# A change to a kernel

A Trainium2 kernel in raw Bass. Each change is traced through the code before it is run; then its result is given, and at the end why.

## The inputs

From the reference program:

~~~python
D_MODEL = 2048
BATCH = 1
SEQ = 256
DEPTH = 1
EPS = 1e-6
CHUNK = 128
A_GROUPS = 8
A_WIDTH = 1024
A_GROUP_DIM = A_WIDTH // A_GROUPS
B_WIDTH = 1024
SHORT_CONV = 3
ATTN_HEADS = 8
ATTN_HEAD_DIM = 128
C_WIDTH = ATTN_HEADS * ATTN_HEAD_DIM
IDX_HEADS = 16
IDX_HEAD_DIM = 64
TOPK_MAX = 256
Q_BLOCK = 128
NUM_BUCKETS = 32
MAX_DISTANCE = 128
NEG_INF = -1e30
SECTION_SIZES = (
    A_WIDTH, A_WIDTH, A_WIDTH,
    B_WIDTH, B_WIDTH, B_WIDTH, B_WIDTH,
    C_WIDTH, C_WIDTH, C_WIDTH, C_WIDTH,
    IDX_HEADS * IDX_HEAD_DIM, IDX_HEAD_DIM, IDX_HEADS,
    D_MODEL, D_MODEL, D_MODEL,
)
IN_COLS = 18512
kernel_name = "hybrid_gated_sgu_shortconv_dsa"
_drawn_inputs = setup_inputs
def setup_inputs(seed: int = 0) -> dict:
    key = jax.random.key(seed)
    ks = jax.random.split(key, 14)
    f32 = jnp.float32
    nrm = lambda k, shape, s: jax.random.normal(k, shape, f32) * s
    return {
        "x": nrm(ks[0], (BATCH, SEQ, D_MODEL), 1.0),
        "norm_g": 1.0 + nrm(ks[1], (DEPTH, D_MODEL), 0.02),
        "w_in": nrm(ks[2], (DEPTH, D_MODEL, IN_COLS), D_MODEL ** -0.5),
        "a_ws": nrm(ks[3], (DEPTH, A_GROUPS, CHUNK, CHUNK), CHUNK ** -0.5),
        "a_b": 1.0 + nrm(ks[4], (DEPTH, A_GROUPS, CHUNK), 0.1),
        "b_conv": nrm(ks[5], (DEPTH, SHORT_CONV, B_WIDTH), SHORT_CONV ** -0.5),
        "p_a": nrm(ks[6], (DEPTH, A_WIDTH, D_MODEL), A_WIDTH ** -0.5),
        "p_b": nrm(ks[7], (DEPTH, B_WIDTH, D_MODEL), B_WIDTH ** -0.5),
        "p_c": nrm(ks[8], (DEPTH, C_WIDTH, D_MODEL), C_WIDTH ** -0.5),
        "w_o": nrm(ks[9], (DEPTH, D_MODEL, D_MODEL), D_MODEL ** -0.5),
        "rel_bias": nrm(ks[10], (NUM_BUCKETS, ATTN_HEADS), 0.5),
        "final_g": 1.0 + nrm(ks[11], (D_MODEL,), 0.02),
    }
def setup_inputs(seed=0):
    import zlib
    import numpy as np
    out = dict(_drawn_inputs(seed))
    spreads = {}
    factors = {'norm_g': 3.01, 'final_g': 8.444, 'a_b': 5.079, 'rel_bias': 4.338}
    for name, (base, spread) in spreads.items():
        noise = np.random.default_rng([zlib.crc32(name.encode()), seed]).standard_normal(out[name].shape)
        drawn = base * np.exp(spread * noise) if base else spread * noise
        out[name] = __import__('jax').numpy.asarray(drawn.astype(out[name].dtype))
    for name, factor in factors.items():
        out[name] = (out[name] * factor).astype(out[name].dtype)
    return out
~~~

## The kernel

This version passes the check below. Parts that the changes do not touch are left out, as marked.

~~~python
from contextlib import ExitStack
import concourse.bass as bass
from concourse import mybir
F32 = mybir.dt.float32
F32R = mybir.dt.float32r
ACT = mybir.ActivationFunctionType
ALU = mybir.AluOpType
AX_X = mybir.AxisListType.X
P = 128
SEQ = 256
D = 2048
T = SEQ // P
KD = D // P
WIDTH = 1024
KW = WIDTH // P
HEADS = 8
IDX_HEADS = 16
IDX_DIM = 64
TOPK = 64
BUCKETS = 32
MAX_DISTANCE = 128
TAPS = 3
TURN = 32
QUARTERS = P // TURN
SKEW = 3 * P
EPS = 1e-6
NEG = -1e30
TAKEN = -3e38
# ... lines 29 to 35 stand in the diff
SUB = KD // KS
SUBP = KW // KS
A_U, A_V, A_Z = 0, 1024, 2048
B_G, B_C, B_X, B_Z = 3072, 4096, 5120, 6144
# ... lines 40 to 48 stand in the diff
PHASE4 = [(B_X, 4)]
PHASE5 = [(A_Z, 2), (A_U, 4), (G_B + 2 * N, 2)]
PHASE6 = [(G_C, 4), (G_A, 4)]
PHASE7 = [(G_B, 2)]
SUB1 = 0
SUB2 = SUB1 + 5 * SUB
SUB3 = SUB2 + 8 * SUB
SUB4 = SUB3 + 2 * SUB
SUB5 = SUB4 + 4 * SUB
SUB6 = SUB5 + 8 * SUB
# ... lines 59 to 78 stand in the diff
    with ExitStack() as ctx:
        def sb(name, shape, dt=F32):
            return ctx.enter_context(nc.sbuf_tensor(name, shape, dt))
        def sem(name):
            return ctx.enter_context(nc.semaphore(name))
# ... lines 84 to 91 stand in the diff
        yh = sb("yh", [P, 3 * KW, SEQ], F32R)
        yl = sb("yl", [P, 3 * KW, SEQ], F32R)
        keep = sb("keep", [P, T, KEEP * N])
        ws_t = sb("ws_t", [P, KW, P])
        ident = sb("ident", [P, P])
        flip_s = sb("flip_s", [P, P])
        iw = sb("iw", [P, T, IDX_HEADS])
        ab_t = sb("ab_t", [P, KW])
        conv_t = sb("conv_t", [P, TAPS, KW])
        stats = sb("stats", [P, 48])
        psum = ctx.enter_context(nc.psum_tensor("psum", [P, 8, N], F32))
        acc = [psum[:, t] for t in range(T)]
        bank = [psum[:, 2 + i] for i in range(6)]
# ... lines 105 to 107 left out
        def chunk(buf, slot, t):
            return buf[:, t, bass.ds(slot * N, N)]
        def block(buf, slot, i):
            return buf[:, :, bass.ds(slot * N + i * P, P)]
        def blk(ap):
            return ap.rearrange("p (a c) -> p a c", c=P)
        def blocks(ap):
            return ap.rearrange("p t (j b) -> p t j b", b=TURN)
        def turned(ap):
            return ap.rearrange("p (t j b) -> p t j b", j=QUARTERS, b=TURN)
        def mirrored(ap):
            return turned(ap)[:, :, :, ::-1]
        def merged_pair(j, i):
            first = (GA + j) * N + 2 * i * P
            return keep[:, :, first:first + 2 * P].rearrange("p t (k c) -> p k t c", c=P)
        def x_start(k):
            j, i = k // KS, k % KS
            first = (KD if j == 0 else 0) + (i * START // KS if j < FINE else i * SEQ)
            return start_s[j][:, first:first + SEQ]
        def w_start(k):
            j, i = k // KS, k % KS
            if j < FINE:
                first = (KD if j == 0 else 0) + i * START // KS + SEQ
                return start_s[j][:, first:first + N]
# ... lines 132 to 139 stand in the diff
            return first + k, keep[:, :, slot * N + k * P:slot * N + (k + 2) * P].rearrange("p t (k c) -> p k t c", c=P)
        x_s = section(keep, 4, 4)
        squared = keep[:, 0, 8 * N:16 * N]
        start_all = early.rearrange("p t c -> p (t c)")
        start_s = [keep[:, 1, 8 * N:8 * N + KD + START]] + [start_all[:, (j - 1) * START:j * START] for j in range(1, SUB)]
        g_t = start_s[0][:, 0:KD]
# ... lines 146 to 148 left out
        onehot = early[0:BUCKETS, 0, 2560:2560 + SKEW]
        rel = early[0:BUCKETS, 0, 3072:3072 + HEADS]
        table = early[0:HEADS, 0, 3584:3584 + SKEW]
        ik_n = keep[:, :, 7 * N:7 * N + IDX_DIM]
        iw_n = keep[:, :, 7 * N + IDX_DIM:7 * N + IDX_DIM + IDX_HEADS]
        bias = keep[:, 0, 8 * N:12 * N].rearrange("p (h s) -> p h s", h=HEADS)
# ... lines 155 to 166 stand in the diff
        qk_t = blk(qk_x)
        logit = keep[:, 1, 14 * N:14 * N + 384]
        prob = keep[:, 1, 15 * N:15 * N + 384]
# ... lines 170 to 172 left out
        nmax, rowsum, rrow = stats[:, 16:18], stats[:, 18:20], stats[:, 20:22]
# ... lines 174 to 176 left out
        conv_y = early[:, 0, 3 * N + SEQ:4 * N]
# ... lines 178 to 181 left out
        x_o = section(keep, 2, 4)
        fg_all = keep[:, 0, 10 * N:14 * N]
# ... lines 184 to 190 stand in the diff
        raw_loaded = [sem(f"raw_loaded{s}") for s in range(RING)]
        high_split = sem("high_split")
        low_split = sem("low_split")
        first_high, first_low, first_x = sem("first_high"), sem("first_low"), sem("first_x")
        sub_used = sem("sub_used")
        tile0_done = sem("tile0_done")
# ... lines 197 to 209 stand in the diff
        silu_ready, gate_step = sem("silu_ready"), sem("gate_step")
        qk_turned, qk_landed, logit_done = sem("qk_turned"), sem("qk_landed"), sem("logit_done")
        soft_step, prob_ready, prob_turned, prob_landed = sem("soft_step"), sem("prob_ready"), sem("prob_turned"), sem("prob_landed")
        pv_done, yc_step = sem("pv_done"), sem("yc_step")
# ... lines 214 to 220 stand in the diff
        wsg_ready, mix_done, ya_ready = sem("wsg_ready"), sem("mix_done"), sem("ya_ready")
        yh_ready, yl_ready = sem("yh_ready"), sem("yl_ready")
# ... lines 223 to 227 left out
        xf_ready, inv_ready, stored = sem("xf_ready"), sem("inv_ready"), sem("stored")
# ... lines 229 to 233 left out
        def _(sp):
# ... lines 235 to 237 left out
            def load(n, slot, k0, weights, col, width=N, fresh=False):
                if not fresh:
                    sp.wait_ge(low_split, n - RING + 1)
                sp.dma_start(raw[:, slot, 0:KS * width].rearrange("p (k c) -> p k c", k=KS),
                             weights[:, k0:k0 + KS, bass.ds(col, width)]).then_inc(raw_loaded[slot], 16)
            for g in range(FINE):
                for k in range(KS):
                    there = slice(0 if g == k == 0 else KD + (KS * g + k) * START // KS, KD + (KS * g + k + 1) * START // KS)
                    base = 0 if g == 0 else KD + g * START
                    sp.dma_start(start_s[g][:, there.start - base:there.stop - base], started[:, there]).then_inc(start_loaded[KS * g + k], 16)
# ... lines 248 to 260 stand in the diff
                    for g in range(SUB):
                        load(first + SUB * c + g, (SUB1 + g) % RING, KS * g, w_in_v, col + N * c)
                first += SUB * count
            with sp.Fori(0, 4) as j:
# ... lines 265 to 278 left out
            for i in range(2):
                half = slice(i * WIDTH, (i + 1) * WIDTH)
                sp.wait_ge(y_ready[i], 2)
                sp.dma_start(out_v[:, 0, half], y_out[:, 0, half]).then_inc(stored, 16)
# ... lines 283 to 288 left out
        def _(pool):
# ... lines 290 to 301 left out
            pool.wait_ge(small_loaded, 16 * 6)
            pool.affine_select(out=ws_t[:], in_=ws_t[:], compare_op=ALU.is_ge, fill=0.0, base=0,
                               pattern=[[0, KW], [1, P]], channel_multiplier=-1).then_inc(ws_masked, 1)
            pool.wait_ge(table_ready, 1)
            pool.dma_start(table_dram, table).then_inc(table_stored, 16)
            pool.wait_ge(table_stored, 16)
            for i in range(QUARTERS):
                pool.dma_start(bias[i * TURN:(i + 1) * TURN],
                               bass.AP(table_dram.tensor, P - TURN - i * TURN, [[1, TURN], [SKEW, HEADS], [1, SEQ]])).then_inc(bias_loaded, 16)
            def spill(src, away, spilled):
                count = src.shape[1] // P
                for i in range(QUARTERS):
                    pool.dma_start(bass.AP(away.tensor, i * TURN, [[P, TURN], [TURN * P, count * QUARTERS], [1, TURN]]),
                                   src[i * TURN:(i + 1) * TURN].rearrange("a (j b) -> a j b", b=TURN)).then_inc(spilled, 16)
            def fetch(dst, away, landed):
                count = dst.shape[1] // P
                pool.dma_start(blk(dst), bass.AP(away.tensor, 0, [[P, P], [P * P, count], [1, P]])).then_inc(landed, 16)
            def spill_branch(src, away, spilled, t):
                count = src.shape[2] // P
                for i in range(QUARTERS):
                    pool.dma_start(bass.AP(away.tensor, t * KW * P * P + i * TURN, [[P, TURN], [TURN * P, count * QUARTERS], [1, TURN]]),
                                   src[i * TURN:(i + 1) * TURN, t].rearrange("a (j b) -> a j b", b=TURN)).then_inc(spilled, 16)
            def fetch_branch(dst, away, landed):
# ... lines 325 to 337 stand in the diff
                for i in range(QUARTERS):
                    here = ap[i * TURN:(i + 1) * TURN]
                    if count + i >= 1:
                        pool.wait_ge(done, count + i)
                    pool.affine_select(out=here, in_=here, compare_op=ALU.is_ge, fill=NEG, base=(i + 1) * TURN - 1,
# ... lines 343 to 349 stand in the diff
            pool.wait_ge(bias_loaded, 16 * QUARTERS)
            for h in range(HEADS):
                pool.tensor_tensor(bias_m[:, h, 0:P], bias[:, h, P:SEQ], mask[:, 0:P], ALU.add).then_inc(bias_masked, 1)
                pool.tensor_tensor(bias_m[:, h, P:], bias[:, h], mask[:, P:], ALU.add).then_inc(bias_masked, 1)
            def fetch_probs(v):
                pool.wait_ge(prob_spilled, 64 * v + 64)
# ... lines 356 to 361 left out
            for v in range(HEADS):
# ... lines 363 to 366 left out
                pool.wait_ge(qk_spilled, 64 * v + 64)
# ... lines 368 to 413 left out
        def _(act):
# ... lines 415 to 423 left out
            act.wait_ge(const_ready, 1)
            act.activation(one_root, one, ACT.Sqrt)
            act.wait_ge(start_loaded[0], 16)
            def high_x(k):
                act.wait_ge(start_loaded[piece_of(k)], 16)
                act.activation(hh[:, k], x_start(k), ACT.Copy, scale=g_t[:, k:k + 1]).then_inc(hh_ready, 1)
            for k in range(FINE * KS):
                g, i = k // KS, k % KS
                half = slice(i * N, (i + 1) * N)
                act.wait_ge(start_loaded[k], 16)
                act.copy(wh[:, g, half], w_start(k)).then_inc(high_split if i else first_high, 1)
                if k + 1 < FINE * KS:
                    high_x(k + 1)
            for j in range(FINE, SUB):
                for k in range(KS * j, KS * j + KS):
                    high_x(k)
                if j >= RING:
                    act.wait_ge(sub_used, j + 1 - RING)
                act.copy(wh[:, j % RING], w_start(KS * j)).then_inc(high_split, 1)
            def square(i):
                t, half = i // 2, slice(i % 2 * WIDTH, (i % 2 + 1) * WIDTH)
                act.wait_ge(xn_loaded[i], 32)
                act.activation(squared[:, i * WIDTH:(i + 1) * WIDTH], x_s[:, t, half], ACT.Square, scale=D ** -0.5,
# ... lines 447 to 460 stand in the diff
                        square(g - 3)
# ... lines 462 to 474 stand in the diff
            def relus(i):
                act.wait_ge(index_done, i + 1)
# ... lines 477 to 508 stand in the diff
                        for t in range(T):
                            here = keep[:, t, CZ * N:(CZ + 2) * N]
                            z = act.activation(here, here, ACT.Silu, scale=inv[:, t:t + 1])
                        z.then_inc(silu_ready, 1)
                    if g == SUB - 1:
                        move(CH3 + c, chunk(keep, BC + c, 0))
# ... lines 515 to 520 left out
            act.wait_ge(evac[1], CH5)
            act.wait_ge(evac[0], CH5)
# ... lines 523 to 631 left out
        def _(dve):
# ... lines 633 to 650 left out
            for k in range(FINE * KS):
                g, i = k // KS, k % KS
                half = slice(i * N, (i + 1) * N)
                dve.wait_ge(*((high_split, g + 1) if i else (first_high, g + 1)))
                dve.tensor_tensor(wl[:, g, half], w_start(k), wh[:, g, half].bitcast(F32),
                                  ALU.subtract).then_inc(low_split if i else first_low, 1)
                low_x(k)
            for j in range(FINE, SUB):
# ... lines 659 to 661 left out
                dve.tensor_tensor(wl[:, j % RING], w_start(KS * j), wh[:, j % RING].bitcast(F32), ALU.subtract).then_inc(low_split, 1)
            def inverse():
                dve.wait_ge(root_done, 1)
                dve.reciprocal(inv, root).then_inc(norm_step, 1)
                dve.wait_ge(norm_step, 1)
                dve.wait_ge(var_done, 1)
                dve.tensor_tensor(tmp2, inv, var, ALU.mult).then_inc(norm_step, 1)
                dve.wait_ge(norm_step, 2)
                dve.tensor_tensor(tmp2, tmp2, inv, ALU.mult).then_inc(norm_step, 1)
                dve.wait_ge(norm_step, 3)
                dve.tensor_scalar(tmp2, tmp2, -0.5, 1.5, ALU.mult, ALU.add).then_inc(norm_step, 1)
                dve.wait_ge(norm_step, 4)
# ... lines 674 to 689 stand in the diff
                        dve.wait_ge(sq_done, 2 * T)
                        dve.scalar_tensor_tensor(var, ssq[:, :, 0], EPS, ssq[:, :, 1], ALU.add, ALU.add).then_inc(var_done, 1)
                    if c == 2 and g == 3:
# ... lines 693 to 700 stand in the diff
                for h in range(2):
                    dve.wait_ge(relu_ready, 2 * i + h + 1)
                    for t, s in enumerate((slice(0, P), slice(P, 384))):
                        if t == 0:
# ... lines 705 to 740 stand in the diff
                    t, s = n % 2, (slice(0, P), slice(P, 384))[n % 2]
                    if n == 0:
# ... lines 743 to 745 left out
                    dve.max(top8[:, t], score[:, s]).then_inc(top_step, 1)
                    dve.wait_ge(top_step, 2 * n + 1)
                    dve.match_replace(score[:, s], top8[:, t], score[:, s], TAKEN).then_inc(top_step, 1)
                    if g == SUB - 1:
# ... lines 750 to 756 stand in the diff
                        move(0, SUB4 + SUB * c + g, chunk(early, BX + c, 1))
                    split_ahead(SUB4, c, SUB, g)
            dve.wait_ge(evac[0], CH5)
            dve.wait_ge(evac[1], CH5)
            dve.tensor_tensor(section(early, BX), section(early, BX), section(keep, BC), ALU.mult).then_inc(gate_step, 1)
            dve.wait_ge(silu_ready, 2)
            dve.tensor_tensor(section(early, BG), section(early, BG), section(early, BZ), ALU.mult).then_inc(gate_step, 1)
            dve.wait_ge(bias_masked, 2 * QUARTERS + 2 * HEADS)
            def logits_masked(v):
                dve.wait_ge(logit_done, v + 1)
                dve.scalar_tensor_tensor(logit, bank[1][:, 0:384], SCALE,
                                         bias_m[:, bass.ds(v, 1)].rearrange("p a s -> p (a s)"),
                                         ALU.mult, ALU.add).then_inc(soft_step, 1)
# ... lines 770 to 773 left out
                dve.tensor_scalar(nmax, tmp2, -1.0, None, ALU.mult).then_inc(soft_step, 1)
            def turn_heads(v, i):
                if i >= 1:
                    dve.wait_ge(qk_landed, 16 * v)
                for w, slot in enumerate((Q, K)):
                    dve.transpose((turned if w else mirrored)(qk_b)[:, T * w:T * w + T], blocks(block(early, slot, v))).then_inc(qk_turned, 1)
# ... lines 780 to 947 left out
            def scale(t, i):
# ... lines 949 to 983 left out
        def _(pe):
            def product(n, slot, g, last, high, low, k0, q, ks=KS, free=None, dst=acc, tiles=range(T), close=False, width=N):
                pe.wait_ge(low_split, n + 1)
                w_h, w_l = (w[:, slot, 0:ks * width].rearrange("p (k c) -> p k c", k=ks) for w in (wh, wl))
                for t in tiles:
                    into = dst[t] if width == N else dst[t][:, 0:width]
                    tok = slice(t * P, (t + 1) * P)
                    if g == 0 and free is not None:
                        pe.wait_ge(free[t], q)
                    for j in range(ks):
                        h, l = high[:, k0 + j, tok], low[:, k0 + j, tok]
                        start, stop = g == 0 and j == 0, (last or close and t == 1) and j == ks - 1
                        pe.matmul(into, h, w_h[:, j], start=start, stop=False)
                        pe.matmul(into, h, w_l[:, j], start=False, stop=False)
                        mm = pe.matmul(into, l, w_h[:, j], start=False, stop=stop)
                    if last and t == 0:
                        mm.then_inc(tile0_done, 1)
                if T - 1 in tiles:
                    mm.then_inc(sub_used, 1)
            def transpose(dst, src, order=ident):
                return pe.transpose(dst, src, order[:])
# ... lines 1005 to 1007 left out
            def early_product(k0, count, slot, wait):
                w_h, w_l = (w[:, slot].rearrange("p (k c) -> p k c", k=KS)[:, k0 % KS:k0 % KS + count] for w in (wh, wl))
                high, low = wait
                tok = [slice(t * P, (t + 1) * P) for t in range(T)]
                pe.wait_ge(*high)
# ... lines 1013 to 1016 left out
                pe.wait_ge(*low)
# ... lines 1018 to 1021 left out
                for t in range(T):
                    for j in range(count):
                        mm = pe.matmul(acc[t], hl[:, k0 + j, tok[t]], w_h[:, j], start=False, stop=False)
                return mm
            for k in range(FINE * KS):
                g, i = k // KS, k % KS
                mm = early_product(k, 1, g, ((high_split, g + 1), (low_split, g + 1)) if i else ((first_high, g + 1), (first_low, g + 1)))
                if i:
                    mm.then_inc(sub_used, 1)
            for g in range(FINE, SUB):
                if g < SUB - 1:
# ... lines 1033 to 1058 stand in the diff
                        q, n = iq_s[:, h, t * P:(t + 1) * P], (t + 1) * P
# ... lines 1060 to 1079 stand in the diff
            with pe.Fori(0, 4) as c:
                for g in range(SUB):
                    product(SUB4 + SUB * c + g, (SUB1 + g) % RING, g, g == SUB - 1, hh, hl, KS * g, CH4 + c, free=evac)
            def values(v, i):
# ... lines 1084 to 1090 left out
                pe.matmul(bank[3][:, P:SEQ], p[2], vs[1], start=False, stop=True).then_inc(pv_done, 1)
            def logits(v, i):
# ... lines 1093 to 1097 left out
                pe.matmul(bank[1][:, P:384], q[1], qk_x[:, SEQ:], start=True, stop=True).then_inc(logit_done, 1)
# ... lines 1099 to 1131 left out
            def outputs(j, first):
                for n in range(3 * SUBP):
                    b, g = n // SUBP, n % SUBP
                    free = evac if b == 0 or not first else None
# ... lines 1136 to 1155 left out
            for i in range(2):
                cols, dst = slice(i * SEQ, (i + 1) * SEQ), psum[:, i, 0:SEQ]
                for k in range(RING * KS, KD):
                    slot, j = (SUB1 + k // KS) % RING, k % KS
                    w_h, w_l = (w[:, slot].rearrange("p (k c) -> p k c", k=KS)[:, j, cols] for w in (wh, wl))
                    pe.matmul(dst, hh[:, k, P:], w_h, start=k == RING * KS, stop=False)
                    pe.matmul(dst, hh[:, k, P:], w_l, start=False, stop=False)
                    mm = pe.matmul(dst, hl[:, k, P:], w_h, start=False, stop=k == KD - 1)
                    if i == 1 and k % KS == KS - 1:
                        mm.then_inc(sub_used, 1)
                if i == 0:
                    mm.then_inc(half_done, 1)
# ... lines 1168 to 1174 stand in the diff
def first_visit(c):
    return c if isinstance(c, int) else 3
_INS = ['x', 'norm_g', 'w_in', 'a_ws', 'a_b', 'b_conv', 'p_a', 'p_b', 'p_c', 'w_o', 'rel_bias', 'final_g']
def _constants():
    import numpy as np
    eye = np.eye(P, dtype=np.float32)
# ... lines 1181 to 1184 left out
    onehot = (np.arange(BUCKETS)[:, None] == bucket[None]).astype(np.float32)
    flip = eye.reshape(QUARTERS, TURN, P)[:, ::-1].reshape(P, P)
    return {"flip": np.ascontiguousarray(flip), "buckets": onehot}
def kernel(**inputs):
# ... lines 1189 to 1192 left out
    arrays = {name: np.ascontiguousarray(inputs[name]) for name in _INS}
# ... lines 1194 to 1196 left out
    arrays["b_conv"] = np.ascontiguousarray(arrays["b_conv"][0].reshape(TAPS * KW, P).T)
    arrays.update(_constants())
    x_turned = arrays["x"][0].T.reshape(KD, P, SEQ).transpose(1, 0, 2)
    w_first = arrays["w_in"][0][:, C_Z:C_Z + N].reshape(KD, P, N).transpose(1, 0, 2)
    pieces = [arrays["norm_g"]]
    for j in range(SUB):
# ... lines 1203 to 1208 stand in the diff
    r = run_bass_kernel_spmd(nc, [arrays], core_ids=[0])
    return r.results[0]["out"]
~~~

## The check

Each version is built for the chip and then run in the instruction-level simulator with its race detector on. The run must end, and the outputs must be finite and agree with the reference within bounds. A version can fail by a data race, a semaphore race, a deadlock, NaN or inf, wrong values, a read of memory that it has not written, or a refusal by the build. The simulator fills memory that was never written with NaN and refuses most reads of bytes that still belong to an earlier tile. The race detector takes semaphore waits and drains, with what follows from them, as order. Queue order serves between TensorE's matmuls and transposes, except in the row-tile case below; on another engine it does not order a compute instruction's write after an earlier compute instruction's read, whatever the distance. It also counts as data races, when nothing orders them, two engines on one PSUM bank and 32-partition quadrant, reads included; two matmuls from different row tiles of one tiling mode into one bank and quadrant; and two Pool instructions in which different Q7 cores both read or both write the same 16 partitions, the cores being counted from each operand's start partition. A wait on an engine's compute instruction covers its earlier compute instructions. Most reads of SBUF or PSUM bytes last written under another tensor's name are refused, padding included.

## Change 1, to the kernel above

~~~diff
--- before.py
+++ after.py
@@ -29,7 +29,7 @@
 SCALE = float(P) ** -0.5
 WARM_UP = 8
 START = 2 * (SEQ + 512)
-FINE = 2
+FINE = 3
 N = 512
 RING = 4
 KS = 2
@@ -40,9 +40,10 @@
 C_Q, C_K, C_V, C_Z = 7168, 8192, 9216, 10240
 I_Q, I_K = 11264, 12288
 G_A, G_B, G_C = 12368, 14416, 16464
-IQW = 368
-IQ_CHUNKS = 3
-IQ_LAST = 288
+MID = 296
+LATE = 64
+IQW = SEQ - LATE
+IQB = N // P
 PHASE1 = [(C_Z, 2)]
 PHASE2 = [(C_Q, 6), (B_G, 2)]
 PHASE3 = [(B_C, 2)]
@@ -59,20 +60,20 @@
 SUB7 = SUB6 + 8 * SUB
 SUBP0 = SUB7 + 2 * SUB
 SUBO = SUBP0 + 4 * 3 * SUBP
-CH1, CH2, CH3, CH4, CH5, CH6, CH7, CHP, CHO = 0, 5, 13, 15, 19, 27, 35, 37, 49
+CH1, CH2, CH3, CH4, CH5, CH6, CH7, CHP, CHO = 0, 3, 11, 13, 17, 25, 33, 35, 47
 Q, K, V, BG, BX, BZ = 0, 2, 4, 6, 8, 10
 EARLY = 12
 CZ, IQ, BC, AZ, YB, AU, AV, GB, GC, GA = 0, 2, 2, 2, 2, 4, 6, 6, 10, 14
 KEEP = 18
 def trunk(nc, x, norm_g, w_in, a_ws, a_b, b_conv, p_a, p_b, p_c, w_o, rel_bias, final_g,
-          flip, buckets, started, out):
+          flip, buckets, started, middle, out):
     table_dram = nc.dram_tensor("bias_table", (HEADS, SKEW), F32).ap()
-    iq_away, prob_away, qk_away, cg_away = (nc.dram_tensor(f"{n}_away", (w, P, P), F32).ap()
-                                            for n, w in (("iq", T), ("prob", 3), ("qk", 2 * T), ("cg", 2 * T)))
+    prob_away, qk_away, cg_away = (nc.dram_tensor(f"{n}_away", (w, P, P), F32).ap()
+                                   for n, w in (("prob", 3), ("qk", 2 * T), ("cg", 2 * T)))
     merged_away = nc.dram_tensor("merged_away", (2 * KW, P, P), F32).ap()
     yc_away, ya_away = (nc.dram_tensor(f"{n}_away", (T, KW, P, P), F32).ap() for n in ("yc", "ya"))
     rows = lambda w: w.rearrange("(k p) n -> p k n", p=P)
-    w_in_v, w_o_v = rows(w_in[0]), rows(w_o[0])
+    w_in_v, w_o_v, middle_v = rows(w_in[0]), rows(w_o[0]), rows(middle)
     p_v = [rows(p_c[0]), rows(p_a[0]), rows(p_b[0])]
     x_v = x[0].rearrange("(t p) d -> p t d", p=P)
     out_v = out[0].rearrange("(t p) d -> p t d", p=P)
@@ -84,8 +85,8 @@
         raw = sb("raw", [P, RING, KS * N])
         wh = sb("wh", [P, RING, KS * N], F32R)
         wl = sb("wl", [P, RING, KS * N], F32R)
-        hh = sb("hh", [P, KD, SEQ], F32R)
-        hl = sb("hl", [P, KD, SEQ], F32R)
+        hx = sb("hx", [P, 2, KD, SEQ], F32R)
+        hh, hl = hx[:, 0], hx[:, 1]
         guard = nc.sbuf_tensor("early", [P, T, EARLY * N], F32)
         early = guard.__enter__()
         guard.__exit__(None, None, None)
@@ -132,8 +133,14 @@
             return start_s[j][:, KS * SEQ:]
         def high_of(k):
             return (hh_ready, k) if k else (first_x, 1)
-        def queries(c, t):
-            return keep[:, t, IQ * N + c * IQW:IQ * N + c * IQW + (IQW if c < IQ_CHUNKS - 1 else IQ_LAST)]
+        def queries(c):
+            return keep[:, 1, bass.ds(IQ * N + c * IQW, IQW)]
+        def low_queries(b):
+            return keep[:, 0, IQ * N + b * IQW:IQ * N + (b + 1) * IQW]
+        def reversed_quarters(ap):
+            return ap.rearrange("p (a b) -> p a b", b=TURN)[:, :, ::-1]
+        def rest_of_c(t):
+            return keep[:, t, CZ * N + N + MID:CZ * N + 2 * N], ik_n[:, t], iw_n[:, t]
         def branch_pair(i):
             slot, first = ((CZ, 0), (AU, KW), (YB, 2 * KW))[i // 4]
             k = 2 * (i % 4)
@@ -155,12 +162,13 @@
         bias_m = keep[:, 0, 12 * N:18 * N].rearrange("p (h s) -> p h s", h=HEADS)
         score = keep[:, 0, 4 * N:4 * N + 384]
         relu = keep[:, 0, 5 * N:5 * N + 768].rearrange("p (h s) -> p h s", h=2)
-        iq_b = keep[:, 1, 4 * N:4 * N + SEQ]
-        iq_x = keep[:, 1, 5 * N:5 * N + SEQ]
         ik_h, ik_l = yl[:, 4 * N // SEQ * 2], yl[:, 4 * N // SEQ * 2 + 1]
         iq_s = yl[:, 4 * N // SEQ * 2 + 2:4 * N // SEQ * 2 + 4]
         halves = (slice(0, IDX_DIM), slice(IDX_DIM, P))
+        turned_keys, turned_weights = bank[5][0:IDX_DIM, 0:SEQ], bank[5][:, SEQ:SEQ + T * IDX_HEADS]
         mask = keep[:, 1, 6 * N:6 * N + 384]
+        def iq_bank(c, b):
+            return bank[((0, 1, 2, 4), (3, 5, 0, 1))[c][b]]
         top8 = stats[:, 0:16].rearrange("p (b c) -> p b c", b=2)
         qk_b = keep[:, 1, 12 * N:13 * N]
         qk_x = keep[:, 1, 13 * N:14 * N]
@@ -184,7 +192,7 @@
         y_out = section(keep, 14, 4)
         ssq = stats[:, 22:32].rearrange("p (t c) -> p t c", t=T)
         var, root, inv, tmp2 = stats[:, 32:34], stats[:, 34:36], stats[:, 36:38], stats[:, 38:40]
-        rest, warm = stats[:, 40:42], stats[:, 42:43]
+        rest, warm, inv_sq = stats[:, 40:42], stats[:, 42:43], stats[:, 44:46]
         start_loaded = [sem(f"start_loaded{i}") for i in range(SUB + FINE)]
         xn_loaded = [sem(f"xn_loaded{i}") for i in range(2 * T)]
         ident_ready, small_loaded = sem("ident_ready"), sem("small_loaded")
@@ -197,13 +205,14 @@
         evac = [sem(f"evac{t}") for t in range(T)]
         sq_done, var_done, root_done = sem("sq_done"), sem("var_done"), sem("root_done")
         norm_step = sem("norm_step")
-        const_ready, ik_done, ik_ready = sem("const_ready"), sem("ik_done"), sem("ik_ready")
+        const_ready, keys_turned, ik_ready = sem("const_ready"), sem("keys_turned"), sem("ik_ready")
+        inv_sq_ready, zero_ready = sem("inv_sq_ready"), sem("zero_ready")
         blank_ready = sem("blank_ready")
         hh_ready, hl_ready, iw_ready = sem("hh_ready"), sem("hl_ready"), sem("iw_ready")
         ws_masked = sem("ws_masked")
         table_done, table_ready, table_stored = sem("table_done"), sem("table_ready"), sem("table_stored")
-        bias_loaded, iwf_done = sem("bias_loaded"), sem("iwf_done")
-        iq_turned, iq_landed = sem("iq_turned"), sem("iq_landed")
+        bias_loaded = sem("bias_loaded")
+        iq_done, iq_copied, iq_summed = sem("iq_done"), sem("iq_copied"), sem("iq_summed")
         iq_high, iq_low = sem("iq_high"), sem("iq_low")
         index_done, relu_ready, score_step = sem("index_done"), sem("relu_ready"), sem("score_step")
         score_masked, top_step, mask_ready, bias_masked = sem("score_masked"), sem("top_step"), sem("mask_ready"), sem("bias_masked")
@@ -214,7 +223,7 @@
         rrow_ready, norm_prob = sem("rrow_ready"), sem("norm_prob")
         cg_turned, cg_landed = sem("cg_turned"), sem("cg_landed")
         conv_step = sem("conv_step")
-        iq_spilled, qk_spilled, prob_spilled = sem("iq_spilled"), sem("qk_spilled"), sem("prob_spilled")
+        qk_spilled, prob_spilled = sem("qk_spilled"), sem("prob_spilled")
         cg_spilled, yc_spilled, ya_spilled = sem("cg_spilled"), sem("yc_spilled"), sem("ya_spilled")
         yc_turned, yc_landed = sem("yc_turned"), sem("yc_landed")
         ya_turned, ya_landed = sem("ya_turned"), sem("ya_landed")
@@ -248,13 +257,15 @@
             for g in range(FINE, SUB):
                 sp.dma_start(start_s[g], started[:, KD + g * START:KD + (g + 1) * START]).then_inc(start_loaded[FINE + g], 16)
             for g in range(SUB):
-                load(SUB + g, g % RING, KS * g, w_in_v, C_Z + N, fresh=g < RING)
+                load(SUB + g, g % RING, KS * g, middle_v, 0, MID, fresh=g < RING)
                 if g >= RING:
                     load_rows(2 * (g - RING))
                     load_rows(2 * (g - RING) + 1)
-            for c in range(IQ_CHUNKS):
-                for g in range(SUB):
-                    load(SUB * (2 + c) + g, g % RING, KS * g, w_in_v, I_Q + IQW * c, IQW)
+            for g in range(SUB):
+                load(2 * SUB + g, g % RING, KS * g, middle_v, MID, MID)
+            for c in range(2):
+                for g in range(SUB):
+                    load(SUB * (3 + c) + g, g % RING, KS * g, w_in_v, I_Q + N * c)
             first = SUB2
             for col, count in PHASE2 + PHASE3 + PHASE4 + PHASE5 + PHASE6 + PHASE7:
                 with sp.Fori(0, count) as c:
@@ -325,13 +336,6 @@
                 count = dst.shape[2] // P
                 for t in range(T):
                     pool.dma_start(blk(dst[:, t]), bass.AP(away.tensor, t * KW * P * P, [[P, P], [P * P, count], [1, P]])).then_inc(landed, 16)
-            for c in range(KW):
-                pool.wait_ge(iq_turned, c + 1)
-                spill(iq_b, iq_away, iq_spilled)
-                pool.wait_ge(iq_spilled, 64 * c + 64)
-                if c >= 1:
-                    pool.wait_ge(iq_low, c)
-                fetch(iq_x, iq_away, iq_landed)
             pool.wait_ge(score_step, 1 + 4 * HEADS)
             pool.wait_ge(ws_masked, 1)
             def causal(ap, done, count):
@@ -343,7 +347,7 @@
                                        pattern=[[-1, P]], channel_multiplier=-1).then_inc(done, 1)
             for n, c in enumerate((0, SEQ)):
                 causal(score[:, c:c + P], score_masked, QUARTERS * n)
-            pool.wait_ge(mask_ready, 1)
+            pool.wait_ge(mask_ready, 3)
             for c in (0, SEQ):
                 causal(mask[:, c:c + P], bias_masked, QUARTERS * (c // SEQ))
             pool.wait_ge(bias_masked, 2 * QUARTERS)
@@ -447,14 +451,24 @@
                                accum_out=ssq[:, t, i % 2:i % 2 + 1]).then_inc(sq_done, 1)
             def move_out(c):
                 act.wait_ge(tile0_done, c + 1)
-                if c < 2:
-                    act.copy(chunk(keep, CZ + c, 0), acc[0]).then_inc(evac[0], 1)
-                elif c < 4:
-                    act.activation(queries(c - 2, 0), acc[0][:, 0:IQW], ACT.Copy, scale=inv[:, 0:1]).then_inc(evac[0], 1)
+                if c == 0:
+                    act.copy(chunk(keep, CZ, 0), acc[0]).then_inc(evac[0], 1)
+                elif c == 1:
+                    act.copy(keep[:, 0, CZ * N + N:CZ * N + N + MID], acc[0][:, 0:MID]).then_inc(evac[0], 1)
                 else:
-                    act.activation(queries(c - 2, 0), acc[0][:, 0:IQ_LAST], ACT.Copy, scale=inv[:, 0:1])
-                    act.activation(keep[:, 0, 7 * N:7 * N + IQW - IQ_LAST], acc[0][:, IQ_LAST:IQW], ACT.Copy,
-                                   scale=inv[:, 0:1]).then_inc(evac[0], 1)
+                    act.wait_ge(inv_sq_ready, 1)
+                    z, k, w = rest_of_c(0)
+                    act.copy(z, acc[0][:, 0:N - MID])
+                    act.activation(k, acc[0][:, N - MID:N - MID + IDX_DIM], ACT.Copy, scale=inv[:, 0:1])
+                    act.activation(w, acc[0][:, N - MID + IDX_DIM:MID], ACT.Copy, scale=inv_sq[:, 0:1]).then_inc(evac[0], 1)
+            def copy_low(c, b):
+                if b < IQB - 1:
+                    act.wait_ge(iq_done, (IQB - 1) * c + b + 1)
+                else:
+                    act.wait_ge(sub_used, SUB * (3 + c) + SUB)
+                if c:
+                    act.wait_ge(iq_summed, b + 1)
+                act.copy(low_queries(b), iq_bank(c, b)[:, IQW:2 * IQW]).then_inc(iq_copied, 1)
             for c in range(5):
                 for g in range(0 if c else RING, SUB):
                     if c == 1 and 3 <= g < 7:
@@ -462,13 +476,17 @@
                     if c == 2 and g == 1:
                         act.wait_ge(var_done, 1)
                         act.activation(root, var, ACT.Sqrt).then_inc(root_done, 1)
-                    if c == 2 and g == SUB - 1:
-                        act.wait_ge(inv_ready, 1)
                     if c == 3 and g == 4:
                         act.wait_ge(table_done, 1)
                         act.copy(table, bank[3][0:HEADS, 0:SKEW]).then_inc(table_ready, 1)
-                    if g == SUB - 1:
+                        act.wait_ge(keys_turned, 1)
+                        act.mul(iw[:], turned_weights.rearrange("p (t h) -> p t h", t=T),
+                                IDX_HEADS ** -0.5 * IDX_DIM ** -0.5).then_inc(iw_ready, 1)
+                    if g == SUB - 1 and c < 3:
                         move_out(c)
+                    if g == SUB - 1 and c >= 3:
+                        for b in range(IQB):
+                            copy_low(c - 3, b)
                     n = SUB * c + g + RING
                     act.wait_ge(sub_used, n - RING + 1)
                     split(n, n % RING, n // RING, KS * width_of(n))
@@ -477,32 +495,27 @@
                 act.wait_ge(score_step, 4 * i + 1)
                 for h in range(2):
                     act.activation(relu[:, h], bank[1 + h][:, 0:384], ACT.Relu).then_inc(relu_ready, 1)
-            def high_queries(c, first):
-                act.wait_ge(iq_landed, 16 * c + 16)
-                if not first:
+            def high_queries(c):
+                if first_visit(c) >= 1:
                     act.wait_ge(index_done, c)
-                act.copy(iq_s[halves[0], 0], iq_x[halves[0]])
-                act.copy(iq_s[halves[1], 1], iq_x[halves[1]]).then_inc(iq_high, 1)
-            def index_chunk(c, before, after):
-                for g in range(SUB):
-                    if g == 2 and before:
-                        relus(c - 1)
+                for h, half in enumerate(halves):
+                    high = act.copy(iq_s[half, h, LATE:], queries(c)[half])
+                high.then_inc(iq_high, 1)
+            def index_chunk(c):
+                for g in range(SUB):
+                    if g == 1:
+                        high_queries(c)
                     if g == 5:
-                        high_queries(c, not before)
-                    if g == 4 and not before:
-                        act.wait_ge(iwf_done, 1)
-                        act.mul(iw[:], bank[5][:, 0:T * IDX_HEADS].rearrange("p (t h) -> p t h", t=T),
-                                IDX_HEADS ** -0.5 * IDX_DIM ** -0.5).then_inc(iw_ready, 1)
-                    if g == 6 and after:
                         relus(c)
                     if g == SUB - 1:
                         move(CH2 + c, chunk(early, c, 0))
                     split_ahead(SUB2, c, SUB, g)
-            index_chunk(0, False, False)
+            act.wait_ge(iq_summed, 2 * IQB)
+            act.wait_ge(zero_ready, 1)
+            index_chunk(0)
             act.wait_ge(table_stored, 16)
-            with act.Fori(1, 7) as c:
-                index_chunk(c, True, False)
-            index_chunk(7, True, True)
+            with act.Fori(1, KW) as c:
+                index_chunk(c)
             for c in range(2):
                 for g in range(SUB):
                     if c == 0 and g == 1:
@@ -674,16 +687,30 @@
                 dve.tensor_tensor(inv, inv, tmp2, ALU.mult).then_inc(inv_ready, 1)
                 steps[0] = 4
                 dve.wait_ge(inv_ready, 1)
+                dve.tensor_tensor(inv_sq, inv, inv, ALU.mult).then_inc(inv_sq_ready, 1)
             def move_out(c):
                 dve.wait_ge(sub_used, SUB * c + SUB)
-                if c < 2:
-                    dve.tensor_copy(chunk(keep, CZ + c, 1), acc[1]).then_inc(evac[1], 1)
-                elif c < 4:
-                    dve.tensor_scalar(queries(c - 2, 1), acc[1][:, 0:IQW], inv[:, 1:2], None, ALU.mult).then_inc(evac[1], 1)
+                if c == 0:
+                    dve.tensor_copy(chunk(keep, CZ, 1), acc[1]).then_inc(evac[1], 1)
+                elif c == 1:
+                    dve.tensor_copy(keep[:, 1, CZ * N + N:CZ * N + N + MID], acc[1][:, 0:MID]).then_inc(evac[1], 1)
                 else:
-                    dve.tensor_scalar(queries(c - 2, 1), acc[1][:, 0:IQ_LAST], inv[:, 1:2], None, ALU.mult)
-                    dve.tensor_scalar(keep[:, 1, 7 * N:7 * N + IQW - IQ_LAST], acc[1][:, IQ_LAST:IQW], inv[:, 1:2], None,
-                                      ALU.mult).then_inc(evac[1], 1)
+                    dve.wait_ge(inv_sq_ready, 1)
+                    z, k, w = rest_of_c(1)
+                    dve.tensor_copy(z, acc[1][:, 0:N - MID])
+                    dve.tensor_scalar(k, acc[1][:, N - MID:N - MID + IDX_DIM], inv[:, 1:2], None, ALU.mult)
+                    dve.tensor_scalar(w, acc[1][:, N - MID + IDX_DIM:MID], inv_sq[:, 1:2], None, ALU.mult).then_inc(evac[1], 1)
+            def turned_halves():
+                dve.wait_ge(keys_turned, 1)
+                for half in halves:
+                    dve.tensor_copy(ik_h[half], turned_keys).then_inc(ik_ready, 1)
+                dve.wait_ge(ik_ready, 2)
+                for half in halves:
+                    dve.tensor_tensor(ik_l[half], turned_keys, ik_h[halves[0]].bitcast(F32), ALU.subtract).then_inc(ik_ready, 1)
+            def sum_queries(c, b):
+                dve.wait_ge(iq_copied, IQB * c + b + 1)
+                dve.tensor_tensor(reversed_quarters(queries(IQB * c + b)), iq_bank(c, b)[:, 0:IQW].rearrange("p (a b) -> p a b", b=TURN),
+                                  low_queries(b).rearrange("p (a b) -> p a b", b=TURN), ALU.add).then_inc(iq_summed, 1)
             for c in range(5):
                 for g in range(0 if c else RING, SUB):
                     if c == 2 and g == 0:
@@ -693,8 +720,15 @@
                         inverse()
                     if c == 3 and g == 0:
                         dve.memset(score, 0.0).then_inc(score_step, 1)
-                    if g == SUB - 1:
+                        dve.memset(iq_s[:, :, 0:LATE].bitcast(F32), 0.0).then_inc(zero_ready, 1)
+                        dve.memset(mask[0:LATE, 0:P], 0.0).then_inc(mask_ready, 1)
+                    if c == 3 and g == 4:
+                        turned_halves()
+                    if g == SUB - 1 and c < 3:
                         move_out(c)
+                    if g == SUB - 1 and c >= 3:
+                        for b in range(IQB):
+                            sum_queries(c - 3, b)
                     n = SUB * c + g + RING
                     split(n, n % RING, KS * width_of(n))
             def scores(i):
@@ -705,36 +739,23 @@
                             dve.wait_ge(score_step, 4 * i + 2 * h + 1)
                         dve.scalar_tensor_tensor(score[:, s], relu[:, h, s], iw[:, t, bass.ds(2 * i + h, 1)],
                                                  score[:, s], ALU.mult, ALU.add).then_inc(score_step, 1)
-            dve.wait_ge(evac[0], CH2)
-            def index_chunk(c, before, after):
-                for g in range(SUB):
-                    if g == 0:
-                        if before:
-                            dve.wait_ge(iq_landed, 16 * c)
-                        dve.transpose(mirrored(iq_b), blocks(block(keep, IQ, c))).then_inc(iq_turned, 1)
-                    if g == 4 and before:
-                        scores(c - 1)
-                    if g == 4 and not before:
-                        keys = bank[4][0:IDX_DIM, 0:SEQ]
-                        dve.wait_ge(ik_done, 1)
-                        for half in halves:
-                            dve.tensor_copy(ik_h[half], keys).then_inc(ik_ready, 1)
-                        dve.wait_ge(ik_ready, 2)
-                        for half in halves:
-                            dve.tensor_tensor(ik_l[half], keys, ik_h[halves[0]].bitcast(F32), ALU.subtract).then_inc(ik_ready, 1)
-                    if g == 5:
-                        dve.wait_ge(iq_high, c + 1)
-                        for h in range(2):
-                            low = dve.tensor_tensor(iq_s[halves[1 - h], h], iq_x[halves[h]], iq_s[halves[h], h].bitcast(F32),
-                                                    ALU.subtract)
-                        low.then_inc(iq_low, 1)
+            def low_parts(c):
+                dve.wait_ge(iq_high, c + 1)
+                for h, half in enumerate(halves):
+                    low = dve.tensor_tensor(iq_s[halves[1 - h], h, LATE:], queries(c)[half], iq_s[half, h, LATE:].bitcast(F32),
+                                            ALU.subtract)
+                low.then_inc(iq_low, 1)
+            def index_chunk(c):
+                for g in range(SUB):
+                    if g == 2:
+                        low_parts(c)
+                    if g == 6:
+                        scores(c)
                     if g == SUB - 1:
                         move(0, SUB2 + SUB * c + g, chunk(early, c, 1))
                     split_ahead(SUB2, c, SUB, g)
-                    if g == SUB - 1 and after:
-                        scores(c)
             for c in range(KW):
-                index_chunk(c, c >= 1, c == KW - 1)
+                index_chunk(c)
             for c in range(2):
                 for g in range(SUB):
                     n = SUB * c + g
@@ -750,7 +771,8 @@
                         move(0, SUB3 + n, chunk(keep, BC + c, 1))
                     split_ahead(SUB3, c, SUB, g)
             dve.wait_ge(top_step, 2 * 2 * TOPK // 8)
-            dve.tensor_scalar(mask, score, 0.5 * TAKEN, NEG, ALU.is_gt, ALU.mult).then_inc(mask_ready, 1)
+            for there in (mask[LATE:, 0:P], score[LATE:, 0:P]), (mask[:, P:], score[:, P:]):
+                dve.tensor_scalar(*there, 0.5 * TAKEN, NEG, ALU.is_gt, ALU.mult).then_inc(mask_ready, 1)
             with dve.Fori(0, 4) as c:
                 for g in range(SUB):
                     if g == SUB - 1:
@@ -1033,26 +1055,56 @@
                     early_product(KS * g, KS, g % RING, ((high_split, g + 1), (low_split, g + 1))).then_inc(sub_used, 1)
                 else:
                     product(g, g % RING, g, True, hh, hl, KS * g, 0)
-            for c in range(1, 5):
-                for g in range(SUB):
-                    product(SUB * c + g, g % RING, g, g == SUB - 1, hh, hl, KS * g, CH1 + c, free=evac,
-                            width=width_of(SUB * c + g))
-                    if c == 3 and g == 2:
-                        pe.wait_ge(small_loaded, 16 * 6)
-                        pe.matmul(bank[3][0:HEADS, 0:SKEW], rel, onehot, start=True, stop=True).then_inc(table_done, 1)
+            for c in range(1, 3):
+                for g in range(SUB):
+                    product(SUB * c + g, g % RING, g, g == SUB - 1, hh, hl, KS * g, CH1 + c, free=evac, width=MID)
+            def bias_rows():
+                pe.wait_ge(small_loaded, 16 * 6)
+                pe.matmul(bank[3][0:HEADS, 0:SKEW], rel, onehot, start=True, stop=True).then_inc(table_done, 1)
             def turn_keys():
                 pe.wait_ge(ident_ready, 2)
                 for t in range(T):
                     pe.wait_ge(evac[t], CH2)
                 for t in range(T):
-                    mm = transpose(bank[4][0:IDX_DIM, t * P:(t + 1) * P], ik_n[:, t])
-                mm.then_inc(ik_done, 1)
-                pe.matmul(bank[5][:, 0:T * IDX_HEADS], flip_s[:], iw_n, start=True, stop=True).then_inc(iwf_done, 1)
-            def index(i, first=False):
+                    transpose(turned_keys[:, t * P:(t + 1) * P], ik_n[:, t])
+                pe.matmul(turned_weights, flip_s[:], iw_n, start=True, stop=True).then_inc(keys_turned, 1)
+            def free_bank(c, b):
+                if c and b == 0:
+                    pe.wait_ge(table_ready, 1)
+                elif c and b == 1:
+                    pe.wait_ge(ik_ready, 4)
+                    pe.wait_ge(iw_ready, 1)
+                elif c:
+                    pe.wait_ge(iq_summed, b - 1)
+            def queries_product(c, g):
+                n = SUB * (3 + c) + g
+                pe.wait_ge(low_split, n + 1)
+                w_h, w_l = (w[:, g % RING].rearrange("p (k c) -> p k c", k=KS) for w in (wh, wl))
+                for b in range(IQB):
+                    if g == 0:
+                        free_bank(c, b)
+                    both = iq_bank(c, b)[:, 0:2 * IQW].rearrange("p (a q) -> p a q", a=2)
+                    cols = slice(b * P, (b + 1) * P)
+                    for j in range(KS):
+                        k = KS * g + j
+                        if k < KD - 1:
+                            pe.matmul(both, w_h[:, j, cols], hx[:, :, k, LATE:], start=k == 0, stop=False)
+                            mm = pe.matmul(both[:, 0], w_l[:, j, cols], hh[:, k, LATE:], start=False, stop=False)
+                        else:
+                            pe.matmul(both[:, 0], w_l[:, j, cols], hh[:, k, LATE:], start=False, stop=False)
+                            mm = pe.matmul(both, w_h[:, j, cols], hx[:, :, k, LATE:], start=False, stop=True)
+                    if g == SUB - 1 and b < IQB - 1:
+                        mm.then_inc(iq_done, 1)
+                mm.then_inc(sub_used, 1)
+            for c in range(2):
+                for g in range(SUB):
+                    queries_product(c, g)
+                    if c == 0 and g == 2:
+                        bias_rows()
+                        turn_keys()
+            def index(i):
                 pe.wait_ge(iq_low, i + 1)
-                if first:
-                    pe.wait_ge(ik_ready, 4)
-                else:
+                if first_visit(i) >= 1:
                     pe.wait_ge(relu_ready, 2 * i)
                 for h in range(2):
                     for t, s in enumerate((slice(0, P), slice(P, 384))):
@@ -1060,20 +1112,14 @@
                         pe.matmul(bank[1 + h][:, s], q, ik_h[:, 0:n], start=True, stop=False)
                         mm = pe.matmul(bank[1 + h][:, s], q, ik_l[:, 0:n], start=False, stop=True)
                 mm.then_inc(index_done, 1)
-            def index_chunk(c, before, after, first=False):
+            def index_chunk(c):
                 for g in range(SUB):
                     product(SUB2 + SUB * c + g, (SUB1 + g) % RING, g, g == SUB - 1, hh, hl, KS * g, CH2 + c, free=evac)
-                    if g == 2 and not before:
-                        turn_keys()
-                    if g == 1 and before:
-                        index(c - 1, first)
-                    if g == 5 and after:
+                    if g == 4:
                         index(c)
-            index_chunk(0, False, False)
-            index_chunk(1, True, False, first=True)
-            with pe.Fori(2, 7) as c:
-                index_chunk(c, True, False)
-            index_chunk(7, True, True)
+            index_chunk(0)
+            with pe.Fori(1, KW) as c:
+                index_chunk(c)
             for c in range(2):
                 for g in range(SUB):
                     product(SUB3 + SUB * c + g, (SUB1 + g) % RING, g, g == SUB - 1, hh, hl, KS * g, CH3 + c, free=evac)
@@ -1168,7 +1214,7 @@
 def piece_of(k):
     return k if k < FINE * KS else k // KS + FINE
 def width_of(n):
-    return IQW if 2 * SUB <= n < SUB2 else N
+    return MID if SUB <= n < 3 * SUB else N
 def paired(n):
     early = SUB - 2
     return (n // early, n % early) if n < 2 * early else ((n - 2 * early) // 2, early + n % 2)
@@ -1203,6 +1249,7 @@
         x, w = ([a[:, KS * j + i] for i in range(KS)] for a in (x_turned, w_first))
         pieces += [piece for pair in zip(x, w) for piece in pair] if j < FINE else x + w
     arrays["started"] = np.concatenate(pieces, axis=1)
+    arrays["middle"] = np.concatenate([arrays["w_in"][0][:, C_Z + N:C_Z + 2 * N], arrays["w_in"][0][:, I_K:G_A]], axis=1)
     args = [nc.dram_tensor(name, a.shape, F32, kind="ExternalInput").ap() for name, a in arrays.items()]
     out = nc.dram_tensor("out", (1, SEQ, D), F32, kind="ExternalOutput").ap()
     trunk(nc, *args, out)
~~~

### Trace

1. The hunks in order.
 - Constants: FINE 2 to 3; MID=296, LATE=64, IQW=192, IQB=4; CH2 7 to 3 in effect (CH1..CHO renumbered by 2).
 - `middle` input added, `iq_away` dropped, `middle_v` added.
 - `hh`, `hl` become halves of `hx`.
 - `queries`, `low_queries`, `reversed_quarters`, `rest_of_c` work in `keep`; `iq_b`, `iq_x` go; `turned_keys` and `turned_weights` both lie in `bank[5]`; `iq_bank` is added.
 - `inv_sq` in `stats[:, 44:46]`; semaphores `keys_turned`, `inv_sq_ready`, `zero_ready`, `iq_done`, `iq_copied`, `iq_summed`.
 - SP loads of `middle_v` and the query columns; Pool loses the query spill and waits `mask_ready` 3.
 - ACT: `move_out`, `copy_low`, `iw` scaling moved to c=3 g=4, one-chunk index loop.
 - DVE: `inv_sq`, `turned_halves`, `sum_queries`, memsets, `low_parts`, mask in two pieces.
 - PE: two products of width 296, `queries_product`, `turn_keys` at c=0 g=2, index at g=4. The host builds `middle`.

2. Does the load numbering still reach SUB2=40? The opening gives 8, then `SUB + g` 8..15, `2 * SUB + g` 16..23, `SUB * (3 + c) + g` 24..39. That is 40 pieces. `width_of` returns 296 for 8..23 and 512 otherwise, matching. `middle` is 512 + (12368-12288)=592 columns, or 2*296. The last third is 216+64+16=296, as `rest_of_c` cuts it. Consistent.

3. FINE=3: `start_loaded` has 11 entries. `piece_of` gives 0..5 for k<6, then k=6 gives 3+3=6, and k=15 gives 10. SP increments `FINE + g` = 6..10 for g=3..7. `first_high` reaches 3 and `high_split` reaches 3 before j=3. These counts close.

4. Who owns the bytes of `queries`? c=0..7 covers `keep[:,1,2N:5N]`; `low_queries` covers `keep[:,0,2N:3.5N]`. `score` starts at 4N and `relu` at 5N in row 0, `mask` at 6N in row 1, the keys at 7N. The upper part of `queries` overlays `x_s`, whose squares are closed by `dve.wait_ge(sq_done, 2 * T)` at c=2 g=0. No overlap is live.

5. `early` is released before `yh` and `yl` are allocated, so `yl` may lie over its second half. `iq_s` is then floats 10752..11264 of `early`, and `start_s[7]` ends at 7*1536=10752. `ik_h` and `ik_l` do overlap `start_s[7]`, but their write follows `keys_turned`, long after piece 7 was consumed. The memset of `iq_s[:, :, 0:LATE]` touches no start piece. This closes.

6. Arithmetic: queries are no longer scaled by `inv`, and relu is positively homogeneous, so the factor moves into the weights: `w` takes `inv_sq`, `k` keeps `inv`. Tokens below 64 have at most 64 keys, equal to TOPK, so mask 0 plus the causal fill suffices. Their rows are partitions 0..63 even with reversed quarters. `mask_ready` is 1+2=3, as Pool waits.

7. `queries_product`: output [128,2,192] is 384 fp32, within one bank. `start` comes only on the first matmul of a bank (k=0) and clears that bank; the next one, on `both[:, 0]`, accumulates. At k=15 the order turns so that `both` is last. Moving operand `hx[:, :, k, LATE:]` keeps partitions in dim 0. Legal and correct.

8. Banks, first pass: c=0 uses 0,1,2,4; c=1 uses 3,5,0,1. Before c=1 b=0, `table_ready` 1; b=1, `ik_ready` 4 and `iw_ready` 1; b=2 and b=3, `iq_summed` 1 and 2. ACT waits `iq_done` 1,2,3 then `sub_used` 32, and DVE waits `iq_copied` before reading the same bank. ACT's and DVE's query reads (`copy_low`, `sum_queries`) are therefore ordered on every query bank. For c=1, `copy_low` waits `iq_summed` b+1 before overwriting `low_queries(b)`. These close.

9. Deadlock? At n=32 PE needs `low_split` 33, whose split is issued in the c=3 g=4 trip. That trip needs `table_done` and `keys_turned`, raised after n=26. `turn_keys` needs `evac` 3, given by moves 0,1,2. At c=1 g=0 PE waits for sums that need only c=0 finished. No cycle.

10. The moved key transposes: `turned_keys, turned_weights = bank[5][0:IDX_DIM, 0:SEQ], bank[5][:, SEQ:SEQ + T * IDX_HEADS]`. PE writes both and raises only `keys_turned` on the last matmul. Both engines start on that same value. ACT at c=3 g=4: `act.wait_ge(keys_turned, 1)`, then `act.mul(iw[:], turned_weights...)`, reading bank 5, partitions 0..127. DVE at c=3 g=4: `dve.wait_ge(keys_turned, 1)`, then `dve.tensor_copy(ik_h[half], turned_keys)` twice and two subtractions, reading bank 5, partitions 0..63. Does anything order these reads?

11. The increments after the reads are `iw_ready` (ACT) and `ik_ready` (DVE). The printed waits on both are in PE's `free_bank(1, 1)`, later; DVE does not wait `iw_ready`, and ACT does not wait `ik_ready`. A possible indirect order is the split handshake. In trip g=3 the split is n=31, before both blocks. In trip g=4 the split n=32 comes after both blocks in program order, so DVE's wait for ACT's high part of 32 stands after DVE's own bank 5 reads. ACT's `sub_used` wait at that split likewise stands after the `mul`. `turned_halves` waits inside only on its own `ik_ready` 2. Nothing orders the two sides.

12. Do different columns save it? The Trainium skill's PSUM page states that ScalarE and VectorE reads of one bank and 32-partition quadrant collide, read against read and disjoint columns included. Here quadrants 0 and 1 are shared. The earlier version had keys in `bank[4]` and weights in `bank[5]`, so the same pair was in separate banks; merging them creates the conflict.

13. Remaining places: `index(i)` writes banks 1 and 2 after `iq_low`, which follows `iq_high` and thus `iq_summed` 8, so the query reads are over. `scores(c)` follows `relu_ready`, hence ACT's own `iw` write. `low_parts` has inputs starting in one quadrant per half. `iq_s` is rewritten by ACT after `index_done` c; DVE's lower halves follow `iq_high`. No further fault appears.

14. Weighing: data values and waits hold up otherwise, and the build shows no printed cause for refusal. The ACT and DVE reads of bank 5 are unordered on every schedule, since both are released by one increment. The forecast is a PSUM bank conflict at c=3 g=4, reported as a data race.

Verdict before the run: it fails with a data race (chance of passing: 4 in 100).

### Result

The version failed with a data race.

~~~text
PsumBankConflict: PSUM bank conflict (core 0): DVE READ(psum) and the earlier Activation READ(psum) both use PSUM bank 7, partitions 0-31, and nothing orders them: the earlier instruction is Activation instruction #63 and engine DVE is only synchronized with Activation instructions through #61.
Prior Instruction I-1603 : ACT Activation wait:S[keys_turned]>=1 out=[dt.float32@iw_set:[[32, 128], [1, 32]]] in=[dt.float32@psum_set+3840:[[4096, 128], [1, 32]], 0, 0.03125, 0] func=ActivationFunctionType.Identity  update:S[iw_ready]++1
Current Instruction I-2738 : DVE TensorCopy wait:S[keys_turned]>=1 out=[dt.float32r@yl_set+4096:[[6144, 64], [1, 256]]] in=[dt.float32@psum_set+3584:[[4096, 64], [1, 256]]]  update:S[ik_ready]++1
~~~

## Trying a fix

Steps 10 to 12 found it: bank 7 in the message is `bank[5]`, I-1603 is ACT's `iw` scaling and I-2738 is DVE's first `ik_h` copy, both released by `keys_turned` alone. DVE must wait for `iw_ready`; no other printed pair shares the slip.

~~~diff
--- before.py
+++ after.py
@@ -703,4 +703,5 @@
             def turned_halves():
                 dve.wait_ge(keys_turned, 1)
+                dve.wait_ge(iw_ready, 1)
                 for half in halves:
                     dve.tensor_copy(ik_h[half], turned_keys).then_inc(ik_ready, 1)
~~~

`iw_ready` is raised once, by the completing `act.mul`, so all four DVE reads of `bank[5]` follow ACT's read. ACT's block waits for `table_done` and `keys_turned`, both from PE, and for nothing DVE raises later, so no cycle forms. PE already waits for `ik_ready` 4 and `iw_ready` before rewriting the bank. The remaining risk is a second fault that the first report hid, likely in left-out lines if anywhere. Chance of passing: 82 in 100.

The patched version passed the check.

The pass confirms that the wait orders DVE's four reads of `bank[5]` behind ACT's `mul`, and the check finds no second fault; the patched version was not run on a chip. It is a cure and keeps the whole change. It gives up the overlap of the key reads with ACT's table copy and `mul`. From the code, ACT waiting for `ik_ready` 4 before the `mul` would order the pair the other way round, so the wait that the try says DVE "must" have is one of two possible orders.

## Why change 1 failed

The deciding rule is that two engines on one PSUM bank and 32-partition quadrant need an order between their accesses, reads included. It stands in the check's terms and in the Trainium skill's PSUM page. That page measured a ScalarE read with a VectorE read raising `PSUM_COLLISION` and returning wrong data when the streams overlap, so the values on a chip can be wrong; whether these two reads overlap in time there was not measured. Before the change the two reads were in separate banks, so the rule asked for no order between them.

The trace in hindsight. The forecast was right, and steps 10 to 12 decided it.

Step 1 is false in "CH2 7 to 3 in effect": `CH2` goes from 5 to 3. Its "CH1..CHO renumbered by 2" is false for `CH1`, which stays 0. Neither figure is used later; step 9 takes `evac` 3 correctly.

Step 2 is loose in "The last third": `middle` has 592 columns, and the 296 that `rest_of_c` cuts are its second half. The patched version keeps all the other new code, so the check objects to none of it; that settles nothing about the chip.

To carry over. When a change brings the accesses of two engines into one PSUM bank and 32-partition quadrant, reads included, check that waits order those accesses, directly or through another engine; a shared wait on the producing matmul and disjoint columns do not order them.
